# A change to a kernel

A Trainium2 kernel in raw Bass. Each change is traced through the code before it is run; then its result is given, and at the end why.

## The inputs

From the reference program:

~~~python
D_MODEL = 1024
BATCH = 1
SEQ = 256
DEPTH = 2
HEAD_DIM = 64
N_DIFF_HEADS = 4
DIFF_V_DIM = 2 * HEAD_DIM
N_FOX_HEADS = 8
D_DIFF_QK = N_DIFF_HEADS * HEAD_DIM
D_DIFF_OUT = N_DIFF_HEADS * DIFF_V_DIM
D_FOX = N_FOX_HEADS * HEAD_DIM
D_MIX = D_DIFF_OUT + D_FOX
D_IN = 4 * D_DIFF_QK + D_DIFF_OUT + 3 * D_FOX + N_FOX_HEADS
SPLIT_POINTS = (D_DIFF_QK, 2 * D_DIFF_QK, 3 * D_DIFF_QK, 4 * D_DIFF_QK,
                4 * D_DIFF_QK + D_DIFF_OUT,
                4 * D_DIFF_QK + D_DIFF_OUT + D_FOX,
                4 * D_DIFF_QK + D_DIFF_OUT + 2 * D_FOX,
                4 * D_DIFF_QK + D_DIFF_OUT + 3 * D_FOX)
ATTN_SCALE = 1.0 / math.sqrt(HEAD_DIM)
ROPE_DIM = HEAD_DIM // 4
ROPE_THETA = 500000.0
Q_BLOCK = 128
N_MEM = 256
MEM_HEADS = 4
MEM_HEAD_DIM = D_MODEL // MEM_HEADS
MEM_SCALE = 1.0 / math.sqrt(MEM_HEAD_DIM)
D_FF = 2816
N_EXPERTS = 8
TOP_K = 2
D_EXPERT = 3584
N_DENSE = (DEPTH + 1) // 2
N_MOE = DEPTH // 2
EPS = 1e-6
SUBLN_EPS = 1e-5
~~~

The reference program's inputs, by name, type and shape:

~~~text
x: float32 [1, 256, 1024]
mem: float32 [1, 256, 1024]
positions: int32 [1, 256]
norm_mix_g: float32 [2, 1024]
w_in: float32 [2, 1024, 3080]
lam_q1: float32 [2, 64]
lam_k1: float32 [2, 64]
lam_q2: float32 [2, 64]
lam_k2: float32 [2, 64]
diff_subln_g: float32 [2, 128]
fox_bias: float32 [2, 8]
w_out: float32 [2, 1024, 1024]
norm_mem_g: float32 [2, 1024]
mem_norm_g: float32 [2, 1024]
w_mq: float32 [2, 1024, 1024]
w_mkv: float32 [2, 1024, 2048]
w_mo: float32 [2, 1024, 1024]
norm_ffn_g: float32 [2, 1024]
w_ff1: float32 [1, 1024, 2816]
w_ff3: float32 [1, 1024, 2816]
w_ff2: float32 [1, 2816, 1024]
w_router: float32 [1, 1024, 8]
w_e1: float32 [1, 8, 1024, 3584]
w_e3: float32 [1, 8, 1024, 3584]
w_e2: float32 [1, 8, 3584, 1024]
final_norm_g: float32 [1024]
~~~

## The kernel

This version passes the check below. Parts that the changes do not touch are left out, as marked.

~~~python
from contextlib import ExitStack
import math
import numpy as np
import concourse.bass as bass
from concourse import mybir
from concourse.alu_op_type import AluOpType as ALU
F32 = mybir.dt.float32
F32R = mybir.dt.float32r
BF16 = mybir.dt.bfloat16
I32 = mybir.dt.int32
U32 = mybir.dt.uint32
ACT = mybir.ActivationFunctionType
AX = mybir.AxisListType
P = 128
SEQ, D = 256, 1024
TT = SEQ // P
KT = D // P
LAYERS = 2
HD = 64
N_DIFF, N_FOX = 4, 8
# ... lines 21 to 24 left out
C_VF = C_KF + N_FOX * HD
C_FL = C_VF + N_FOX * HD
D_IN = C_FL + N_FOX
ROPE_HALF = HD // 8
MEM_HEADS, MEM_HD = 4, 256
D_FF, D_EXP, N_EXP = 2816, 3584, 8
EPS, SUB_EPS = 1e-6, 1e-5
NEG = -1e30
COLS = 512
UNIT = 2048
RAW, SPLIT = 6, 3
U_IN, U_MKV, U_OUT, U_MQ, U_MO, U_FFN = 0, 12, 20, 24, 28, 32
FF_FULL = D_FF // COLS
U_DENSE = 6 * FF_FULL + 3
L_UNITS = U_FFN + U_DENSE
EXP_CH = D_EXP // COLS
E_UNITS = 6 * EXP_CH
M0 = L_UNITS + U_FFN
ITEMS = N_DIFF + N_FOX
MAPS = 2 * N_DIFF + N_FOX
N_FINAL, N_MEM = 3 * LAYERS, 3 * LAYERS + 1
SPAN = P + SEQ
# ... lines 47 to 58 left out
        h, which = m // 2, m % 2
# ... lines 60 to 62 left out
def trunk(nc, t, out):
    ctx = ExitStack()
    with ctx:
        def sb(name, shape, dt=F32, stack=ctx):
            return stack.enter_context(nc.sbuf_tensor(name, shape, dt))
        def sem(name):
            return ctx.enter_context(nc.semaphore(name))
# ... lines 70 to 76 left out
        junk = sb("junk", [P, D], BF16)
        gain = sb("gain", [P, 65])
# ... lines 79 to 83 left out
        sub_g = sb("sub_g", [P, LAYERS, P])
        fox_b = sb("fox_b", [P, LAYERS * N_FOX])
        eps_c = sb("eps_c", [P, 2])
        pos_i = sb("pos_i", [P, TT], I32)
        cs = sb("cs", [P, 2, TT, ROPE_HALF])
        small = sb("small", [P, 3, KT * 8])
# ... lines 90 to 92 left out
        sub = sb("sub", [P, 5, 8])
# ... lines 94 to 101 left out
        route = sb("route", [P, TT, 12, N_EXP + 2])
# ... lines 103 to 106 left out
        kv = sb("kv", [P, TT, 2 * D], stack=attn)
        qkt = sb("qkt", [P, 16, SEQ], stack=attn)
        decay = sb("decay", [P, N_FOX, SPAN], stack=attn)
        attn.close()
        ffn = ExitStack()
        gate = sb("gate", [P, TT, COLS], stack=ffn)
        g_hi = sb("g_hi", [P, 2, 4, SEQ], F32R, stack=ffn)
        g_lo = sb("g_lo", [P, 2, 4, SEQ], F32R, stack=ffn)
# ... lines 115 to 118 left out
        pick_t = sb("pick_t", [P, TT, P], stack=ffn)
# ... lines 120 to 123 left out
        mixed = proj[:, :, 0:D]
        mem_q = proj[:, :, D:2 * D]
        gain_rows = hn[0:64, 0, 0:P]
        ang = hn[:, 1, 0:256].rearrange("p (s k t i) -> p s k t i", s=8, k=2, t=TT)
        inv_f = hn[:, 1, 512:512 + ROPE_HALF]
        lam_v = kv[:, 0, D:D + 4 * LAYERS * HD].rearrange("p (v n) -> p v n", v=4)
# ... lines 130 to 138 left out
        ps = ctx.enter_context(nc.psum_tensor("ps", [P, 8, COLS], F32))
        def acc(pair):
            return ps[:, 2 * pair:2 * pair + 2, :]
        raw_landed = [sem(f"raw_landed{i}") for i in range(RAW)]
        hi_split, lo_split, unit_used = sem("hi_split"), sem("lo_split"), sem("unit_used")
        x_landed, mem_landed, out_landed = sem("x_landed"), sem("mem_landed"), sem("out_landed")
        const_landed, late_landed = sem("const_landed"), sem("late_landed")
        pool_made, final_step = sem("pool_made"), sem("final_step")
        gains_turned, gains_kept = sem("gains_turned"), sem("gains_kept")
# ... lines 148 to 154 stand in the diff
        acc_free = sem("acc_free")
        dve_step, act_step, pool_step = sem("dve_step"), sem("act_step"), sem("pool_step")
        fl_done, fl_neg, fl_ln, logf_ready = sem("fl_done"), sem("fl_neg"), sem("fl_ln"), sem("logf_ready")
        roped, qk_turned, qk_kept = sem("roped"), sem("qk_turned"), sem("qk_kept")
        cq_done, ck_done, ck_used = sem("cq_done"), sem("ck_done"), sem("ck_used")
        scored, masked, expd, weighed = sem("scored"), sem("masked"), sem("expd"), sem("weighed")
        p_turned, p_kept, pv_done, pv_taken = sem("p_turned"), sem("p_kept"), sem("pv_done"), sem("pv_taken")
        sub_est = sem("sub_est")
        mqk_turned, mqk_kept = sem("mqk_turned"), sem("mqk_kept")
        mscored, mmax, mexpd = sem("mscored"), sem("mmax"), sem("mexpd")
        mp_turned, mp_kept, mpv_done, mpv_taken = sem("mp_turned"), sem("mp_kept"), sem("mpv_done"), sem("mpv_taken")
# ... lines 166 to 169 left out
        e_silu, e_gated, e_turned = sem("e_silu"), sem("e_gated"), sem("e_turned")
        e_hi, e_lo, e_zeroed = sem("e_hi"), sem("e_lo"), sem("e_zeroed")
        pick_made, gathered, xe_hi_kept, xe_lo_kept = sem("pick_made"), sem("gathered"), sem("xe_hi_kept"), sem("xe_lo_kept")
        ye_done, ye_kept, scattered, pick_turned, pick_kept = (
            sem("ye_done"), sem("ye_kept"), sem("scattered"), sem("pick_turned"), sem("pick_kept"))
        summed, hn_gained = sem("summed"), sem("hn_gained")
        def halves(w):
            return w.rearrange("(u k p) n -> u p k n", k=4, p=P)
        w_in = [halves(t["w_in"][l]) for l in range(LAYERS)]
# ... lines 179 to 195 left out
        def _(sp):
            def load(n, src, view=slot4, more=0):
# ... lines 198 to 203 stand in the diff
                if l == 0:
# ... lines 205 to 210 stand in the diff
                            for u in range(2):
                                load(n0 + 2 * c + u, w_in[l][u, :, :, bass.ds((3 * i + c) * COLS, COLS)], more=6 * i)
# ... lines 213 to 216 left out
                if l == 0:
                    f0 = n0 + U_FFN
# ... lines 219 to 230 left out
            def experts(q0):
                with sp.Fori(0, N_EXP) as e:
                    q = E_UNITS * (e + q0)
                    for k in range(4):
                        load(M0 + k, (e1, e3)[k // 2][2 * e + k % 2, :, :, 0:COLS], more=q)
                    with sp.Fori(1, EXP_CH) as j:
                        for k in range(4):
                            load(M0 + 4 + k, (e1, e3)[k // 2][2 * e + k % 2, :, :, bass.ds(j * COLS, COLS)],
                                 more=q + 6 * (j - 1))
                        for u in range(2):
                            load(M0 + 8 + u, e2[2 * EXP_CH * e + 2 * (j - 1) + u], slot2, more=q + 6 * (j - 1))
                    for u in range(2):
                        load(M0 + 6 * EXP_CH - 2 + u, e2[2 * EXP_CH * e + 2 * (EXP_CH - 1) + u], slot2, more=q)
# ... lines 244 to 250 left out
        def _(pool):
            pool.memset(ident[:, :], 0.0).then_inc(pool_step, 1)
            pool.wait_ge(pool_step, 1)
# ... lines 254 to 270 stand in the diff
            pool.affine_select(out=tri[:, 0:P], in_=tri[:, 0:P], compare_op=ALU.is_ge, fill=0.0, base=0,
# ... lines 272 to 276 left out
                      allow_small_or_imprecise_dtypes=True).then_inc(pool_made, 1)
            pool.iota(eight[:, :], pattern=[[1, N_EXP]], base=0, channel_multiplier=0,
                      allow_small_or_imprecise_dtypes=True).then_inc(pool_made, 1)
            pool.wait_ge(ffn_added, 1)
            pool.dma_start(kv[:, :, 0:D], t["mem"][0].rearrange("(t p) n -> p t n", p=P)).then_inc(mem_landed, 16)
            pool.wait_ge(acc_free, 32)
            pool.dma_start(ffn_g[:, :], t["norm_ffn_g"][1].partition_broadcast(P)).then_inc(late_landed, 16)
            pool.dma_start(fin_g[:, :], t["final_norm_g"].partition_broadcast(P)).then_inc(late_landed, 16)
        @block.scalar
        def _(act):
            steps = [0]
            def link(ins):
                steps[0] += 1
                ins.then_inc(act_step, 1)
                act.wait_ge(act_step, steps[0])
            def split(n, more=0, turns=0):
                act.wait_ge(raw_landed[n % RAW], 16 * turns + 16 * (n // RAW + 1))
                if n >= SPLIT:
                    act.wait_ge(unit_used, more + (n - SPLIT + 1))
                act.activation(w_hi[:, n % SPLIT, :], raw[:, n % RAW, :], ACT.Copy).then_inc(hi_split, 1)
# ... lines 297 to 332 stand in the diff
                turn_hi(6 * l + 1, lambda k: 32 + 8 * l + k)
# ... lines 334 to 362 left out
                for s in range(ITEMS + 1):
# ... lines 364 to 370 left out
                    if s == N_DIFF + 1:
                        act.wait_ge(pv_taken, ITEMS * l + N_DIFF)
                        for i in range(N_DIFF):
                            for tt in range(TT):
                                ins = act.activation(junk[:, (2 * i + tt) * P:(2 * i + tt + 1) * P], mixed[:, tt, i * P:(i + 1) * P], ACT.Square,
                                                     accum_out=sub[:, 0, 2 * i + tt:2 * i + tt + 1])
                        link(ins)
# ... lines 378 to 387 stand in the diff
                                   ps[:, 6 + g % 2, :].rearrange("p (b n) -> p b n", b=2), ACT.Copy,
# ... lines 389 to 391 left out
                for s in range(MEM_HEADS + 1):
# ... lines 393 to 398 left out
                    if s >= 1:
                        act.wait_ge(mp_turned, MEM_HEADS * l + s)
                        if s >= 3:
# ... lines 402 to 409 stand in the diff
                    def silu(pair, used, wide=COLS):
                        act.wait_ge(unit_used, used)
# ... lines 412 to 415 left out
                    def keep_hi(pair, buf, want, blocks=4):
# ... lines 417 to 423 stand in the diff
                    keep_hi(0, 0, 1)
# ... lines 425 to 441 left out
            def keep_xe(q):
                for g in range(2):
                    act.wait_ge(gathered, q * 2 + (g + 1))
                    act.activation(xe_hi[:, 4 * g:4 * g + 4, :], ps[:, 5 + g, :].rearrange("p (k n) -> p k n", k=4),
                                   ACT.Copy).then_inc(xe_hi_kept, 1)
# ... lines 447 to 484 stand in the diff
                act.wait_ge(result_ready, tt + 1)
                act.dma_start(out[0, tt * P:(tt + 1) * P, :], result[:, tt, :]).then_inc(out_landed, 16)
        @block.vector
        def _(dve):
            steps = [0]
            def link(ins):
                steps[0] += 1
                ins.then_inc(dve_step, 1)
                dve.wait_ge(dve_step, steps[0])
            def split(n, more=0):
                dve.wait_ge(hi_split, more + (n + 1))
                dve.tensor_tensor(w_lo[:, n % SPLIT, :], raw[:, n % RAW, :], w_hi[:, n % SPLIT, :].bitcast(F32),
                                  ALU.subtract).then_inc(lo_split, 1)
# ... lines 498 to 505 stand in the diff
                                             scalar=gain[:, c:c + 1], in1=x_hi[:, k, :].bitcast(F32),
                                             op0=ALU.mult, op1=ALU.subtract).then_inc(lo_turned, 1)
            def refine(y, v, y0, tmp):
                link(dve.tensor_tensor(tmp, y0, y0, ALU.mult))
                link(dve.tensor_tensor(tmp, tmp, v, ALU.mult))
                link(dve.tensor_scalar(tmp, tmp, -0.5, 1.5, ALU.mult, ALU.add))
                link(dve.tensor_tensor(y, y0, tmp, ALU.mult))
# ... lines 513 to 515 left out
            def norm(number):
                dve.wait_ge(rs_est, number + 1)
# ... lines 518 to 536 stand in the diff
            link(ins)
# ... lines 538 to 542 left out
            for part in (PI_HI, PI_MID, PI_LO):
                link(dve.scalar_tensor_tensor(out=ang[:, 0, :, :, :], in0=ang[:, 3, :, :, :], scalar=-part,
# ... lines 545 to 550 stand in the diff
                    ins = dve.tensor_tensor_reduce(junk[:, (2 * i + l) * HD:(2 * i + l + 1) * HD],
                                                   a, b, 1.0, 0.0, ALU.mult, ALU.add, lam[:, 2 * i + l:2 * i + l + 1])
            ins.then_inc(dots_ready, 1)
            for l in range(LAYERS):
                ins = dve.tensor_scalar(sub_g[:, l, :], sub_g[:, l, :], 1.0 - lam_init(l), None, ALU.mult)
# ... lines 556 to 563 left out
            for l in range(LAYERS):
                n0 = l * L_UNITS
                a0 = 16 * l
                if l:
                    turn_lo(6 * l, lambda k: 8 * l + k)
# ... lines 569 to 575 stand in the diff
                ins.then_inc(source_ready, 1)
                with dve.Fori(0, 2) as i:
# ... lines 578 to 611 left out
                def evict(c, dst):
                    dve.wait_ge(unit_used, n0 + 2 * c + 2)
                    dve.tensor_copy(dst, acc(0)).then_inc(acc_free, 1)
# ... lines 615 to 645 left out
                def take_pv(i):
                    dve.wait_ge(pv_done, ITEMS * l + i + 1)
                    if i < N_DIFF:
                        dve.tensor_copy(mixed[:, :, i * P:(i + 1) * P],
                                        ps[:, 2 + i % 2, 0:2 * P].rearrange("p (t n) -> p t n", t=TT)).then_inc(pv_taken, 1)
                        return
                    f, m = i - N_DIFF, item_maps(i)[0]
                    for tt in range(TT):
# ... lines 654 to 659 stand in the diff
                for f in range(N_FOX):
                    dve.wait_ge(ck_done, N_FOX * l + f + 1)
# ... lines 662 to 664 left out
                    dve.scalar_tensor_tensor(out=decay[:, f, P:SPAN], in0=mask[:, P:SPAN], scalar=cq[:, 1, f:f + 1],
                                             in1=c, op0=ALU.add, op1=ALU.subtract).then_inc(ck_used, 1)
                splits(n0 + 17, n0 + 18)
# ... lines 668 to 709 stand in the diff
                        ins = dve.tensor_scalar(mem_q[:, tt, c * COLS:(c + 1) * COLS], acc(c)[:, tt, :],
                                                root(3 * l + 1, tt), None, ALU.mult)
                    ins.then_inc(acc_free, 1)
# ... lines 713 to 716 left out
                for s in range(MEM_HEADS + 2):
# ... lines 718 to 722 left out
                    if s >= 2:
# ... lines 724 to 726 left out
                        for tt in range(TT):
                            ins = dve.tensor_scalar(mixed[:, tt, i * MEM_HD:(i + 1) * MEM_HD],
                                                    ps[:, 2 + i % 2, tt * SEQ:(tt + 1) * SEQ], einv[:, i, tt:tt + 1],
# ... lines 730 to 743 stand in the diff
                    f0 = n0 + U_FFN
# ... lines 745 to 752 left out
                    def keep_lo(pair, buf, want, blocks=4):
                        dve.wait_ge(ghi_kept, want)
                        dve.tensor_tensor(g_lo[:, buf, 0:blocks, :],
                                          acc(pair).rearrange("p c (b n) -> p (c b) n", n=SEQ)[:, 0:blocks, :],
# ... lines 757 to 763 stand in the diff
                        for r in range(2):
# ... lines 765 to 825 left out
            def make_pick(e, q):
                for tt in range(TT):
                    ins = dve.tensor_scalar(pick[:, tt, :], slots[:, :], posm[:, tt, bass.ds(e, 1)], None, ALU.is_equal)
                ins.then_inc(pick_made, 1)
            def keep_xe(q):
                for g in range(2):
                    dve.wait_ge(xe_hi_kept, q * 2 + (g + 1))
                    dve.tensor_tensor(xe_lo[:, 4 * g:4 * g + 4, :], ps[:, 5 + g, :].rearrange("p (k n) -> p k n", k=4),
                                      xe_hi[:, 4 * g:4 * g + 4, :].bitcast(F32), ALU.subtract).then_inc(xe_lo_kept, 1)
            def accumulate(q, column):
                dve.wait_ge(scattered, q + 1)
                for n, bank in enumerate((5, 6, 7, 2)):
                    tt, c = n // 2, n % 2
                    r = h[:, tt, c * COLS:(c + 1) * COLS]
# ... lines 840 to 880 stand in the diff
                base = steps[0]
# ... lines 882 to 888 stand in the diff
            dve.wait_ge(rs_est, 7)
# ... lines 890 to 904 left out
        def _(pe):
            def mm3(o, xh, xl, wh, wl, first, last, **kw):
# ... lines 907 to 924 stand in the diff
                        for tt in range(TT):
                            c = (k % 2) * SEQ + tt * P
                            ins = pe.transpose(ps[:, 6 + g % 2, c:c + P], src[:, tt, k * P:(k + 1) * P], ident[:, :])
                    ins.then_inc(turned, 1)
            def unit(n, half, pair, tn=None, more=0):
                pe.wait_ge(lo_split, more + (n + 1))
                wh, wl = slot4(w_hi, n, SPLIT), slot4(w_lo, n, SPLIT)
                for k in range(4):
                    kt = 4 * half + k
                    if tn is not None:
                        pe.wait_ge(lo_turned, KT * tn + kt + 1)
                    for tt in range(TT):
                        ins = mm3(acc(pair)[:, tt, :], x_hi[:, kt, tt * P:(tt + 1) * P], x_lo[:, kt, tt * P:(tt + 1) * P],
                                  wh[:, k, :], wl[:, k, :], kt == 0, kt == KT - 1)
                ins.then_inc(unit_used, 1)
# ... lines 940 to 954 left out
            for l in range(LAYERS):
# ... lines 956 to 1035 left out
                for s in range(ITEMS + 2):
# ... lines 1037 to 1042 left out
                        nxt += 1
                    if 1 <= s <= ITEMS:
# ... lines 1045 to 1060 stand in the diff
                    if g == 4:
                        pe.wait_ge(acc_free, a0 + 14)
# ... lines 1063 to 1070 left out
                for s in range(MEM_HEADS + 2):
# ... lines 1072 to 1090 left out
                    if s >= 2:
# ... lines 1092 to 1095 left out
                        for tt in range(TT):
                            for b in range(2):
                                c = (2 * tt + b) * P
                                ins = pe.matmul(ps[:, 2 + i % 2, tt * SEQ:(tt + 1) * SEQ], mem_pt(i)[:, c:c + P],
# ... lines 1100 to 1113 stand in the diff
                            for tt in range(TT):
# ... lines 1115 to 1117 left out
                    def down(n, half, buf, more=0):
                        pe.wait_ge(lo_split, more + (n + 1))
                        wh, wl = slot2(w_hi, n, SPLIT), slot2(w_lo, n, SPLIT)
                        for k in range(2):
                            for tt in range(TT):
                                for c in range(2):
                                    b = 2 * half + k
                                    ins = mm3(ps[:, 4 + 2 * tt + c, :], g_hi[:, buf, b, tt * P:(tt + 1) * P],
# ... lines 1126 to 1133 stand in the diff
                        for r in range(2):
# ... lines 1135 to 1258 left out
~~~

## The check

Each version is built for the chip and then run in the instruction-level simulator with its race detector on. The run must end, and the outputs must be finite and agree with the reference within bounds. A version can fail by a data race, a semaphore race, a deadlock, NaN or inf, wrong values, a read of memory that it has not written, or a refusal by the build. The simulator fills memory that was never written with NaN and refuses most reads of bytes that still belong to an earlier tile.

## Change 1, to the kernel above

~~~diff
--- before.py
+++ after.py
@@ -148,7 +148,7 @@
         ang_ready, sin_ready = sem("ang_ready"), sem("sin_ready")
         dots_ready, lam_exp, small_split = sem("dots_ready"), sem("lam_exp"), sem("small_split")
         rs_est, source_ready, ffn_added = sem("rs_est"), sem("source_ready"), sem("ffn_added")
-        ident_made, gains_landed = sem("ident_made"), sem("gains_landed")
+        ident_made, gains_landed, pos_landed = sem("ident_made"), sem("gains_landed"), sem("pos_landed")
         ffn_rooted, hn_ready, result_ready = sem("ffn_rooted"), sem("hn_ready"), sem("result_ready")
         mem_est, mem_free = sem("mem_est"), sem("mem_free")
         turned, hi_turned, lo_turned = sem("turned"), sem("hi_turned"), sem("lo_turned")
@@ -198,6 +198,20 @@
                 if n >= RAW:
                     sp.wait_ge(lo_split, more + (n - RAW + 1))
                 sp.dma_start(view(raw, n, RAW), src).then_inc(raw_landed[n % RAW], 16)
+            def small_loads():
+                for i, v in enumerate(("lam_q1", "lam_k1", "lam_q2", "lam_k2")):
+                    sp.dma_start(lam_v[:, i, :], t[v].rearrange("l d -> (l d)").partition_broadcast(P)).then_inc(const_landed, 16)
+                sp.dma_start(sub_g[:, :, :], t["diff_subln_g"].partition_broadcast(P)).then_inc(const_landed, 16)
+                sp.dma_start(fox_b[:, :], t["fox_bias"].rearrange("l n -> (l n)").partition_broadcast(P)).then_inc(const_landed, 16)
+                for l in range(LAYERS):
+                    sp.dma_start(small[:, l, :].rearrange("p (k n) -> p k n", n=N_FOX),
+                                 t["w_in"][l].rearrange("(k p) n -> p k n", p=P)[:, :, C_FL:D_IN]).then_inc(const_landed, 16)
+                sp.dma_start(small[:, 2, :].rearrange("p (k n) -> p k n", n=N_EXP),
+                             t["w_router"][0].rearrange("(k p) n -> p k n", p=P)).then_inc(const_landed, 16)
+            gains = (t["norm_mix_g"], t["norm_mem_g"], t["mem_norm_g"], t["norm_ffn_g"])
+            for i, g in enumerate(gains):
+                sp.dma_start(gain_rows[16 * i:16 * i + 16, :],
+                             g.rearrange("l (k p) -> (l k) p", p=P)).then_inc(gains_landed, 16)
             sp.dma_start(h[:, :, :], t["x"][0].rearrange("(t p) n -> p t n", p=P)).then_inc(x_landed, 16)
             for l in range(LAYERS):
                 n0 = l * L_UNITS
@@ -205,6 +219,10 @@
                     for c in range(6):
                         for u in range(2):
                             load(n0 + 2 * c + u, w_in[l][u, :, :, c * COLS:(c + 1) * COLS])
+                            if (c, u) == (0, 1):
+                                small_loads()
+                            if (c, u) == (1, 0):
+                                sp.dma_start(kv[:, :, 0:D], t["mem"][0].rearrange("(t p) n -> p t n", p=P)).then_inc(mem_landed, 16)
                 else:
                     with sp.Fori(0, 2) as i:
                         for c in range(3):
@@ -254,17 +272,7 @@
             pool.affine_select(out=ident[:, :], in_=ident[:, :], compare_op=ALU.not_equal, fill=1.0, base=0,
                                pattern=[[-1, P]], channel_multiplier=1).then_inc(ident_made, 1)
             pool.dma_start(pos_i[:, :], t["positions"].rearrange("b (t p) -> p (b t)", p=P),
-                           allow_slow_non_contiguous=True).then_inc(const_landed, 16)
-            for i, v in enumerate(("lam_q1", "lam_k1", "lam_q2", "lam_k2")):
-                pool.dma_start(lam_v[:, i, :], t[v].rearrange("l d -> (l d)").partition_broadcast(P)).then_inc(const_landed, 16)
-            pool.dma_start(sub_g[:, :, :], t["diff_subln_g"].partition_broadcast(P)).then_inc(const_landed, 16)
-            pool.dma_start(fox_b[:, :], t["fox_bias"].rearrange("l n -> (l n)").partition_broadcast(P)).then_inc(const_landed, 16)
-            for l in range(LAYERS):
-                pool.dma_start(small[:, l, :].rearrange("p (k n) -> p k n", n=N_FOX),
-                               t["w_in"][l].rearrange("(k p) n -> p k n", p=P)[:, :, C_FL:D_IN]).then_inc(const_landed, 16)
-            pool.dma_start(small[:, 2, :].rearrange("p (k n) -> p k n", n=N_EXP),
-                           t["w_router"][0].rearrange("(k p) n -> p k n", p=P)).then_inc(const_landed, 16)
-            pool.dma_start(kv[:, :, 0:D], t["mem"][0].rearrange("(t p) n -> p t n", p=P)).then_inc(mem_landed, 16)
+                           allow_slow_non_contiguous=True).then_inc(pos_landed, 16)
             pool.memset(tri[:, :], 1.0).then_inc(pool_step, 1)
             pool.memset(mask[:, :], 0.0).then_inc(pool_step, 1)
             pool.wait_ge(pool_step, 3)
@@ -297,36 +305,40 @@
             def splits(a, b):
                 for n in range(a, b):
                     split(n)
-            def turn_hi(tn, columns):
-                for g in range(4):
+            def turn_hi(tn, columns, groups=range(4)):
+                for g in groups:
                     act.wait_ge(turned, 4 * tn + g + 1)
                     for k in (2 * g, 2 * g + 1):
                         c = columns(k)
                         act.activation(x_hi[:, k, :], ps[:, 6 + g % 2, (k % 2) * SEQ:(k % 2 + 1) * SEQ], ACT.Copy,
                                        scale=gain[:, c:c + 1]).then_inc(hi_turned, 1)
-            gains = (t["norm_mix_g"], t["norm_mem_g"], t["mem_norm_g"], t["norm_ffn_g"])
-            for i, g in enumerate(gains):
-                act.dma_start(gain_rows[16 * i:16 * i + 16, :],
-                              g.rearrange("l (k p) -> (l k) p", p=P)).then_inc(gains_landed, 16)
             def norm_stats(src, at, inc):
                 for tt in range(TT):
                     link(act.activation(junk[:, :], src[:, tt, 0:D], ACT.Square, accum_out=stat[:, at, tt:tt + 1]))
                 link(act.activation(stat[:, at, 2:4], stat[:, at, 0:2], ACT.Ln, scale=1.0 / D, bias=eps_c[:, 0:1]))
                 act.activation(stat[:, at, 4:6], stat[:, at, 2:4], ACT.Exp, scale=-0.5).then_inc(inc, 1)
+            def half_turns(tn, columns, b, more):
+                splits(b + 3, b + 5)
+                turn_hi(tn, columns, (0, 1))
+                splits(b + 5, b + 7)
+                turn_hi(tn, columns, (2, 3))
+                splits(b + 7, b + 7 + more)
             for l in range(LAYERS):
                 n0 = l * L_UNITS
                 if l == 0:
+                    act.wait_ge(ang_ready, 1)
+                    act.activation(cs[:, :, :, :], ang[:, 4, :, :, :], ACT.Sin).then_inc(sin_ready, 1)
                     act.wait_ge(gains_kept, 1)
                 turn_hi(6 * l, lambda k: 8 * l + k)
                 if l == 0:
-                    splits(n0, n0 + 3)
-                    act.wait_ge(ang_ready, 1)
-                    act.activation(cs[:, :, :, :], ang[:, 4, :, :, :], ACT.Sin).then_inc(sin_ready, 1)
+                    splits(n0, n0 + 1)
+                norm_stats(h, 3 * l, rs_est)
+                if l == 0:
+                    splits(n0 + 1, n0 + 3)
+                    act.wait_ge(mem_landed, 16)
+                    norm_stats(kv, N_MEM, mem_est)
                     act.wait_ge(dots_ready, 1)
                     act.activation(lam[:, 4:8], lam[:, 0:4], ACT.Exp).then_inc(lam_exp, 1)
-                    act.wait_ge(mem_landed, 16)
-                    norm_stats(kv, N_MEM, mem_est)
-                norm_stats(h, 3 * l, rs_est)
                 with act.Fori(0, 2) as i:
                     for k in range(6):
                         split(n0 + 3 + k, 6 * i, i)
@@ -378,10 +390,9 @@
                         link(act.activation(sub[:, 1, :], sub[:, 0, :], ACT.Ln, scale=1.0 / P, bias=eps_c[:, 1:2]))
                         act.activation(sub[:, 2, :], sub[:, 1, :], ACT.Exp, scale=-0.5).then_inc(sub_est, 1)
                 turn_hi(6 * l + 2, lambda k: 64)
-                splits(n0 + 23, n0 + 27)
-                turn_hi(6 * l + 3, lambda k: 16 + 8 * l + k)
+                half_turns(6 * l + 3, lambda k: 16 + 8 * l + k, n0 + U_OUT, 1)
                 norm_stats(h, 3 * l + 1, rs_est)
-                splits(n0 + 27, n0 + 31)
+                splits(n0 + 28, n0 + 31)
                 def keep_mqk(g):
                     act.wait_ge(mqk_turned, 8 * l + g + 1)
                     act.activation(qkt[:, 2 * g:2 * g + 2, :],
@@ -402,8 +413,7 @@
                             act.wait_ge(mpv_done, MEM_HEADS * l + s - 2)
                         act.activation(mem_pt(s - 1), ps[:, 6 + (s - 1) % 2, :], ACT.Copy).then_inc(mp_kept, 1)
                 turn_hi(6 * l + 4, lambda k: 64)
-                splits(n0 + 31, n0 + (35 if l == 0 else 32))
-                turn_hi(6 * l + 5, lambda k: 48 + 8 * l + k)
+                half_turns(6 * l + 5, lambda k: 48 + 8 * l + k, n0 + U_MO, 1 - l)
                 norm_stats(h, 3 * l + 2, rs_est)
                 if l == 0:
                     f0 = n0 + U_FFN
@@ -417,7 +427,6 @@
                         act.wait_ge(g_turned, want)
                         act.activation(g_hi[:, buf, 0:blocks, :], acc(pair).rearrange("p c (b n) -> p (c b) n", n=SEQ)[:, 0:blocks, :],
                                        ACT.Copy).then_inc(ghi_kept, 1)
-                    splits(f0 + 3, f0 + 4)
                     act.wait_ge(ffn_rooted, 1)
                     silu(0, f0 + 2)
                     splits(f0 + 4, f0 + 6)
@@ -447,38 +456,43 @@
             def keep_ye(q):
                 act.wait_ge(ye_done, q + 1)
                 act.activation(ye[:, :].rearrange("p (c n) -> p c n", c=2), ps[:, 2:4, :], ACT.Copy).then_inc(ye_kept, 1)
-            def experts(q0):
-                keep_xe(q0 + q0 // N_EXP)
-                with act.Fori(0, N_EXP) as e:
-                    q = e + q0
-                    more = E_UNITS * q
-                    def s(k, j=0):
-                        split(M0 + k, more + 6 * j, EXP_CH * q + j)
-                    s(0), s(1)
-                    keep_ye(q + q0 // N_EXP)
-                    s(2), s(3)
-                    act.wait_ge(unit_used, more + (M0 + 2))
+            def expert(q, b0, ahead=0):
+                more = E_UNITS * q
+                def s(k, j=0):
+                    split(M0 + k, more + 6 * j, EXP_CH * q + j)
+                for k in range(ahead, 2):
+                    s(k)
+                keep_ye(q + b0)
+                for k in range(max(ahead, 2), 4):
+                    s(k)
+                act.wait_ge(unit_used, more + (M0 + 2))
+                act.activation(gate[:, 0, :], ps[:, 0, :], ACT.Silu).then_inc(e_silu, 1)
+                s(4), s(5)
+                act.wait_ge(pick_turned, q + 1)
+                act.activation(pick_t[:, :, :], ps[:, 3, 0:SEQ].rearrange("p (t n) -> p t n", t=TT), ACT.Copy).then_inc(pick_kept, 1)
+                act.wait_ge(e_turned, EXP_CH * q + 1)
+                act.activation(g_hi[:, 0, :, 0:P], ps[:, 4, :].rearrange("p (b n) -> p b n", b=4), ACT.Copy).then_inc(e_hi, 1)
+                with act.Fori(0, EXP_CH - 1) as j:
+                    s(6, j), s(7, j)
+                    act.wait_ge(unit_used, more + 6 * j + (M0 + 6))
                     act.activation(gate[:, 0, :], ps[:, 0, :], ACT.Silu).then_inc(e_silu, 1)
-                    s(4), s(5)
-                    act.wait_ge(pick_turned, q + 1)
-                    act.activation(pick_t[:, :, :], ps[:, 3, 0:SEQ].rearrange("p (t n) -> p t n", t=TT), ACT.Copy).then_inc(pick_kept, 1)
-                    act.wait_ge(e_turned, EXP_CH * q + 1)
+                    for k in range(8, 12):
+                        s(k, j)
+                    act.wait_ge(e_turned, EXP_CH * q + j + 2)
                     act.activation(g_hi[:, 0, :, 0:P], ps[:, 4, :].rearrange("p (b n) -> p b n", b=4), ACT.Copy).then_inc(e_hi, 1)
-                    with act.Fori(0, EXP_CH - 1) as j:
-                        s(6, j), s(7, j)
-                        act.wait_ge(unit_used, more + 6 * j + (M0 + 6))
-                        act.activation(gate[:, 0, :], ps[:, 0, :], ACT.Silu).then_inc(e_silu, 1)
-                        for k in range(8, 12):
-                            s(k, j)
-                        act.wait_ge(e_turned, EXP_CH * q + j + 2)
-                        act.activation(g_hi[:, 0, :, 0:P], ps[:, 4, :].rearrange("p (b n) -> p b n", b=4), ACT.Copy).then_inc(e_hi, 1)
-                    keep_xe(q + q0 // N_EXP + 1)
-                keep_ye(q0 + N_EXP + q0 // N_EXP)
-            experts(0)
+                keep_xe(q + b0 + 1)
+            keep_xe(0)
+            expert(0, 0, ahead=3)
+            with act.Fori(1, N_EXP) as e:
+                expert(e, 0)
+            keep_ye(N_EXP)
             act.wait_ge(over_ready, 1)
             over = act.value_load(n_over[0:1, 0:1], min_val=0, max_val=SEQ)
             with act.If(over > 0):
-                experts(N_EXP)
+                keep_xe(N_EXP + 1)
+                with act.Fori(0, N_EXP) as e:
+                    expert(e + N_EXP, 1)
+                keep_ye(2 * N_EXP + 1)
             act.wait_ge(summed, 1)
             norm_stats(h, N_FINAL, rs_est)
             for tt in range(TT):
@@ -498,8 +512,8 @@
             def splits(a, b):
                 for n in range(a, b):
                     split(n)
-            def turn_lo(tn, columns):
-                for k in range(KT):
+            def turn_lo(tn, columns, tiles=range(KT)):
+                for k in tiles:
                     dve.wait_ge(hi_turned, KT * tn + k // 2 * 2 + 2)
                     c = columns(k)
                     dve.scalar_tensor_tensor(out=x_lo[:, k, :], in0=ps[:, 6 + k // 2 % 2, (k % 2) * SEQ:(k % 2 + 1) * SEQ],
@@ -518,19 +532,14 @@
                 rstd(number)
             def root(number, tt):
                 return stat[:, number, 6 + tt:7 + tt]
-            link(dve.memset(gain[:, 64:65], 1.0))
-            dve.wait_ge(gains_turned, 1)
-            dve.tensor_copy(gain[:, 0:64], ps[:, 0, 0:64]).then_inc(gains_kept, 1)
-            dve.wait_ge(gains_kept, 1)
-            turn_lo(0, lambda k: k)
-            splits(0, 3)
             for i in range(ROPE_HALF):
                 f = float(np.float32(500000.0) ** np.float32(-2.0 * i / (2 * ROPE_HALF)))
                 ins = dve.memset(inv_f[:, i:i + 1], f)
             dve.memset(eps_c[:, 0:1], EPS)
             dve.memset(eps_c[:, 1:2], SUB_EPS)
-            dve.memset(route[:, :, :, :], 0.0)
-            dve.wait_ge(const_landed, 16 * 10)
+            dve.memset(gain[:, 64:65], 1.0)
+            link(ins)
+            dve.wait_ge(pos_landed, 16)
             link(dve.tensor_copy(pos_f, pos_i[:, :]))
             for tt in range(TT):
                 ins = dve.tensor_scalar(ang[:, 0, 1, tt, :], inv_f, pos_f[:, tt:tt + 1], None, ALU.mult)
@@ -545,6 +554,15 @@
                                               in1=ang[:, 0, :, :, :], op0=ALU.mult, op1=ALU.add))
             link(dve.tensor_scalar(ang[:, 0, 0, :, :], ang[:, 0, 0, :, :], math.pi / 2, None, ALU.add))
             dve.tensor_scalar(ang[:, 4, :, :, :], ang[:, 0, :, :, :], SIN_MAX, -SIN_MAX, ALU.min, ALU.max).then_inc(ang_ready, 1)
+            link(dve.memset(route[:, :, :, :], 0.0))
+            dve.wait_ge(gains_turned, 1)
+            dve.tensor_copy(gain[:, 0:64], ps[:, 0, 0:64]).then_inc(gains_kept, 1)
+            dve.wait_ge(gains_kept, 1)
+            turn_lo(0, lambda k: k)
+            splits(0, 1)
+            norm(0)
+            splits(1, 3)
+            dve.wait_ge(const_landed, 16 * 9)
             for i in range(2):
                 for l in range(LAYERS):
                     a, b = lam_v[:, 2 * i, l * HD:(l + 1) * HD], lam_v[:, 2 * i + 1, l * HD:(l + 1) * HD]
@@ -569,7 +587,8 @@
                 if l == 0:
                     dve.wait_ge(mem_est, 1)
                     rstd(N_MEM)
-                norm(3 * l)
+                else:
+                    norm(3 * l)
                 dve.wait_ge(mem_landed, 16 * (l + 1))
                 for tt in range(TT):
                     ins = dve.tensor_scalar(hn[:, tt, :], kv[:, tt, 0:D], root(N_MEM, tt), None, ALU.mult)
@@ -654,6 +673,16 @@
                         ins = dve.tensor_scalar(mixed[:, tt, 2 * N_DIFF * HD + f * HD:2 * N_DIFF * HD + (f + 1) * HD],
                                                 ps[:, 2 + i % 2, tt * HD:(tt + 1) * HD], einv[:, m, tt:tt + 1], None, ALU.mult)
                     ins.then_inc(pv_taken, 1)
+                def norm_heads():
+                    dve.wait_ge(sub_est, l + 1)
+                    link(dve.tensor_scalar(sub[:, 1, :], sub[:, 0, :], 1.0 / P, SUB_EPS, ALU.mult, ALU.add))
+                    refine(sub[:, 4, :], sub[:, 1, :], sub[:, 2, :], sub[:, 3, :])
+                    for i in range(N_DIFF):
+                        for tt in range(TT):
+                            o = mixed[:, tt, i * P:(i + 1) * P]
+                            ins = dve.scalar_tensor_tensor(out=o, in0=o, scalar=sub[:, 4, 2 * i + tt:2 * i + tt + 1],
+                                                           in1=sub_g[:, l, :], op0=ALU.mult, op1=ALU.mult)
+                    ins.then_inc(source_ready, 1)
                 dve.wait_ge(pool_made, 5)
                 dve.wait_ge(cq_done, l + 1)
                 link(dve.tensor_copy(cq[:, :, :], ps[:, 4, 0:TT * N_FOX].rearrange("p (t n) -> p t n", t=TT)))
@@ -668,42 +697,41 @@
                 evict(7, kv[:, :, COLS:2 * COLS])
                 nxt = n0 + 18
                 for s in range(ITEMS + 2):
+                    if s == 2:
+                        evict(8, kv[:, :, 2 * COLS:3 * COLS])
+                    if 1 <= s <= N_DIFF:
+                        weigh(s - 1)
                     if s < ITEMS:
                         for m in item_maps(s):
                             mask_map(m)
                     if s < 5:
                         split(nxt)
                         nxt += 1
-                    if s >= 1 and s - 1 < ITEMS:
+                    if s == 5:
+                        evict(9, kv[:, :, 3 * COLS:4 * COLS])
+                    if N_DIFF < s <= ITEMS:
                         weigh(s - 1)
-                    if s == 2:
-                        evict(8, kv[:, :, 2 * COLS:3 * COLS])
-                    if s == 4:
-                        evict(9, kv[:, :, 3 * COLS:4 * COLS])
                     if s >= 2:
                         take_pv(s - 2)
-                dve.wait_ge(sub_est, l + 1)
-                link(dve.tensor_scalar(sub[:, 1, :], sub[:, 0, :], 1.0 / P, SUB_EPS, ALU.mult, ALU.add))
-                refine(sub[:, 4, :], sub[:, 1, :], sub[:, 2, :], sub[:, 3, :])
-                for i in range(N_DIFF):
-                    for tt in range(TT):
-                        o = mixed[:, tt, i * P:(i + 1) * P]
-                        ins = dve.scalar_tensor_tensor(out=o, in0=o, scalar=sub[:, 4, 2 * i + tt:2 * i + tt + 1],
-                                                       in1=sub_g[:, l, :], op0=ALU.mult, op1=ALU.mult)
-                ins.then_inc(source_ready, 1)
+                    if s == N_DIFF + 4:
+                        norm_heads()
                 turn_lo(6 * l + 2, lambda k: 64)
                 def add_chunk(c, unit):
                     dve.wait_ge(unit_used, unit + 1)
                     r = h[:, :, c * COLS:(c + 1) * COLS]
                     dve.tensor_tensor(r, r, acc(c % 2), ALU.add).then_inc(acc_free, 1)
-                splits(n0 + 23, n0 + 24)
-                add_chunk(0, n0 + U_OUT + 1)
-                splits(n0 + 24, n0 + 26)
-                add_chunk(1, n0 + U_OUT + 3)
-                splits(n0 + 26, n0 + 27)
-                turn_lo(6 * l + 3, lambda k: 16 + 8 * l + k)
+                def half_turns(tn, columns, b, more):
+                    splits(b + 3, b + 4)
+                    add_chunk(0, b + 1)
+                    splits(b + 4, b + 5)
+                    turn_lo(tn, columns, range(4))
+                    splits(b + 5, b + 6)
+                    add_chunk(1, b + 3)
+                    splits(b + 6, b + 7)
+                    turn_lo(tn, columns, range(4, 8))
+                    splits(b + 7, b + 7 + more)
+                half_turns(6 * l + 3, lambda k: 16 + 8 * l + k, n0 + U_OUT, 1)
                 norm(3 * l + 1)
-                splits(n0 + 27, n0 + 28)
                 def evict_q(c):
                     dve.wait_ge(unit_used, n0 + U_MQ + 2 * c + 2)
                     for tt in range(TT):
@@ -730,14 +758,7 @@
                                                     None, ALU.mult)
                         ins.then_inc(source_ready if i == MEM_HEADS - 1 else mpv_taken, 1)
                 turn_lo(6 * l + 4, lambda k: 64)
-                splits(n0 + 31, n0 + 32)
-                add_chunk(0, n0 + U_MO + 1)
-                if l == 0:
-                    splits(n0 + 32, n0 + 34)
-                add_chunk(1, n0 + U_MO + 3)
-                if l == 0:
-                    splits(n0 + 34, n0 + 35)
-                turn_lo(6 * l + 5, lambda k: 48 + 8 * l + k)
+                half_turns(6 * l + 5, lambda k: 48 + 8 * l + k, n0 + U_MO, 1 - l)
                 norm(3 * l + 2)
                 if l == 0:
                     dve.sem_inc(ffn_rooted, 1)
@@ -757,7 +778,7 @@
                                           g_hi[:, buf, 0:blocks, :].bitcast(F32), ALU.subtract).then_inc(glo_kept, 1)
                     dve.wait_ge(lo_turned, KT * (6 * l + 6))
                     dve.memset(ps[:, 4:8, :], 0.0).then_inc(out_zeroed, 1)
-                    splits(f0 + 3, f0 + 6)
+                    splits(f0 + 4, f0 + 6)
                     gated_chunk(1, f0 + 4, 1)
                     keep_lo(0, 0, 1)
                     with dve.Fori(0, (FF_FULL - 1) // 2) as i:
@@ -840,41 +861,40 @@
                     ins = dve.scalar_tensor_tensor(out=r, in0=ps[:, bank, :], scalar=comb[:, tt, bass.ds(column, 1)],
                                                    in1=r, op0=ALU.mult, op1=ALU.add)
                 return ins
-            def experts(q0):
-                b0 = q0 // N_EXP
-                make_pick(0, 0)
-                keep_xe(q0 + b0)
-                with dve.Fori(0, N_EXP) as e:
-                    q = e + q0
-                    more = E_UNITS * q
-                    for k in range(6):
-                        split(M0 + k, more)
-                    dve.wait_ge(e_silu, EXP_CH * q + 1)
-                    dve.wait_ge(unit_used, more + (M0 + 4))
+            def expert(e, q0, b0, ahead=0):
+                q = e + q0
+                more = E_UNITS * q
+                for k in range(ahead, 6):
+                    split(M0 + k, more)
+                dve.wait_ge(e_silu, EXP_CH * q + 1)
+                dve.wait_ge(unit_used, more + (M0 + 4))
+                dve.tensor_tensor(gate[:, 0, :], ps[:, 1, :], gate[:, 0, :], ALU.mult).then_inc(e_gated, 1)
+                accumulate(q + b0, e).then_inc(hn_gained, 1)
+                dve.wait_ge(pick_turned, q + 1)
+                make_pick(e + 1, q + 1)
+                dve.wait_ge(pick_kept, q + 1)
+                dve.wait_ge(hn_gained, q + b0 + 1)
+                dve.memset(ps[:, 2:4, :], 0.0).then_inc(e_zeroed, 1)
+                dve.wait_ge(e_hi, EXP_CH * q + 1)
+                dve.tensor_tensor(g_lo[:, 0, :, 0:P], ps[:, 4, :].rearrange("p (b n) -> p b n", b=4),
+                                  g_hi[:, 0, :, 0:P].bitcast(F32), ALU.subtract).then_inc(e_lo, 1)
+                with dve.Fori(0, EXP_CH - 1) as j:
+                    for k in range(6, 10):
+                        split(M0 + k, more + 6 * j)
+                    dve.wait_ge(e_silu, EXP_CH * q + j + 2)
+                    dve.wait_ge(unit_used, more + 6 * j + (M0 + 8))
                     dve.tensor_tensor(gate[:, 0, :], ps[:, 1, :], gate[:, 0, :], ALU.mult).then_inc(e_gated, 1)
-                    accumulate(q + b0, e).then_inc(hn_gained, 1)
-                    dve.wait_ge(pick_turned, q + 1)
-                    make_pick(e + 1, q + 1)
-                    dve.wait_ge(pick_kept, q + 1)
-                    dve.wait_ge(hn_gained, q + b0 + 1)
-                    dve.memset(ps[:, 2:4, :], 0.0).then_inc(e_zeroed, 1)
-                    dve.wait_ge(e_hi, EXP_CH * q + 1)
+                    for k in range(10, 12):
+                        split(M0 + k, more + 6 * j)
+                    dve.wait_ge(e_hi, EXP_CH * q + j + 2)
                     dve.tensor_tensor(g_lo[:, 0, :, 0:P], ps[:, 4, :].rearrange("p (b n) -> p b n", b=4),
                                       g_hi[:, 0, :, 0:P].bitcast(F32), ALU.subtract).then_inc(e_lo, 1)
-                    with dve.Fori(0, EXP_CH - 1) as j:
-                        for k in range(6, 10):
-                            split(M0 + k, more + 6 * j)
-                        dve.wait_ge(e_silu, EXP_CH * q + j + 2)
-                        dve.wait_ge(unit_used, more + 6 * j + (M0 + 8))
-                        dve.tensor_tensor(gate[:, 0, :], ps[:, 1, :], gate[:, 0, :], ALU.mult).then_inc(e_gated, 1)
-                        for k in range(10, 12):
-                            split(M0 + k, more + 6 * j)
-                        dve.wait_ge(e_hi, EXP_CH * q + j + 2)
-                        dve.tensor_tensor(g_lo[:, 0, :, 0:P], ps[:, 4, :].rearrange("p (b n) -> p b n", b=4),
-                                          g_hi[:, 0, :, 0:P].bitcast(F32), ALU.subtract).then_inc(e_lo, 1)
-                    keep_xe(q + b0 + 1)
-                return b0
-            experts(0)
+                keep_xe(q + b0 + 1)
+            make_pick(0, 0)
+            keep_xe(0)
+            expert(0, 0, 0, ahead=3)
+            with dve.Fori(1, N_EXP) as e:
+                expert(e, 0, 0)
             link(accumulate(N_EXP, N_EXP))
             over = dve.value_load(n_over[0:1, 0:1], min_val=0, max_val=SEQ)
             with dve.If(over > 0):
@@ -882,7 +902,10 @@
                 link(dve.tensor_scalar(posm[:, :, 0:8], posm[:, :, 0:8], -float(P), None, ALU.add))
                 dve.memset(pick_t[:, :, :], 0.0).then_inc(comb_ready, 1)
                 dve.memset(ps[:, 2:4, :], 0.0).then_inc(comb_ready, 1)
-                experts(N_EXP)
+                make_pick(0, N_EXP)
+                keep_xe(N_EXP + 1)
+                with dve.Fori(0, N_EXP) as e:
+                    expert(e, N_EXP, 1)
                 link(accumulate(2 * N_EXP + 1, N_EXP))
                 steps[0] = base
             dve.sem_inc(summed, 1)
@@ -907,18 +930,24 @@
                 pe.matmul(o, xh, wh, start=first, stop=False, **kw)
                 pe.matmul(o, xh, wl, start=False, stop=False, **kw)
                 return pe.matmul(o, xl, wh, start=False, stop=last, **kw)
-            def turn(tn):
+            def turn(tn, groups=range(4)):
                 l, which = tn // 6, tn % 6
                 src = (h, hn, mixed, h, mixed, h)[which]
-                if which in (1, 2, 4):
-                    pe.wait_ge(source_ready, 3 * l + (1, 2, 4).index(which) + 1)
+                if which in (1, 2):
+                    pe.wait_ge(source_ready, 3 * l + which)
                 elif tn == 0:
                     pe.wait_ge(x_landed, 16)
                 elif which == 0:
                     pe.wait_ge(ffn_added, 1)
-                for g in range(4):
+                for g in groups:
                     if which in (3, 5) and g % 2 == 0:
                         pe.wait_ge(acc_free, 16 * l + (11 if which == 3 else 15) + g // 2)
+                    if which == 2 and g >= 2:
+                        pe.wait_ge(pv_taken, ITEMS * l + N_DIFF + 4 * (g - 1))
+                    if which == 4 and g < 3:
+                        pe.wait_ge(mpv_taken, (MEM_HEADS - 1) * l + g + 1)
+                    if which == 4 and g == 3:
+                        pe.wait_ge(source_ready, 3 * l + 3)
                     if g >= 2:
                         pe.wait_ge(lo_turned, KT * tn + 2 * (g - 2) + 2)
                     for k in (2 * g, 2 * g + 1):
@@ -1045,16 +1074,22 @@
                         turn_p(s - 1)
                     if s >= 2:
                         pv(s - 2)
+                def half_turns(tn, b, after=True):
+                    unit(b, 0, 0, tn=tn - 1)
+                    unit(b + 1, 1, 0, tn=tn - 1)
+                    unit(b + 2, 0, 1)
+                    turn(tn, (0, 1))
+                    unit(b + 3, 1, 1)
+                    if after:
+                        unit(b + 4, 0, 0, tn=tn)
+                    turn(tn, (2, 3))
+                    if after:
+                        unit(b + 5, 1, 0, tn=tn)
                 turn(6 * l + 2)
                 pe.wait_ge(acc_free, a0 + 10)
-                for c in range(2):
-                    for u in range(2):
-                        unit(n0 + U_OUT + 2 * c + u, u, c, tn=6 * l + 2 if c == 0 else None)
-                turn(6 * l + 3)
-                pe.wait_ge(acc_free, a0 + 12)
-                for c in range(2):
-                    for u in range(2):
-                        unit(n0 + U_MQ + 2 * c + u, u, c, tn=6 * l + 3 if c == 0 else None)
+                half_turns(6 * l + 3, n0 + U_OUT)
+                unit(n0 + U_MQ + 2, 0, 1)
+                unit(n0 + U_MQ + 3, 1, 1)
                 for g in range(8):
                     if g >= 2:
                         pe.wait_ge(mqk_kept, 8 * l + g - 1)
@@ -1100,14 +1135,9 @@
                                                 kv[:, b, D + i * MEM_HD:D + (i + 1) * MEM_HD], start=b == 0, stop=b == 1)
                         ins.then_inc(mpv_done, 1)
                 turn(6 * l + 4)
-                for c in range(2):
-                    for u in range(2):
-                        unit(n0 + U_MO + 2 * c + u, u, c, tn=6 * l + 4 if c == 0 else None)
-                turn(6 * l + 5)
+                half_turns(6 * l + 5, n0 + U_MO, after=l == 0)
                 if l == 0:
                     f0 = n0 + U_FFN
-                    pe.wait_ge(acc_free, a0 + 16)
-                    pe.wait_ge(lo_turned, KT * (6 * l + 6))
                     def turn_g(pair, want, blocks=4):
                         pe.wait_ge(gated, want)
                         for b in range(blocks):
@@ -1126,8 +1156,8 @@
                                               g_lo[:, buf, b, tt * P:(tt + 1) * P], wh[:, k, c * COLS:(c + 1) * COLS],
                                               wl[:, k, c * COLS:(c + 1) * COLS], False, False, skip_group_check=True)
                         ins.then_inc(unit_used, 1)
-                    for k in range(4):
-                        unit(f0 + k, k % 2, k // 2)
+                    unit(f0 + 2, 0, 1)
+                    unit(f0 + 3, 1, 1)
                     turn_g(0, 1)
                     pe.wait_ge(out_zeroed, 1)
                     with pe.Fori(0, (FF_FULL - 1) // 2) as i:
~~~

### Trace

1. The hunks in order.
 - Semaphores: `pos_landed` is added.
 - SP: gain rows, nine small loads and the first `mem` load move onto this queue (hn, lam_v, sub_g, fox_b, small, kv).
 - Pool: the nine small loads and the first `mem` load go; `pos_i` signals `pos_landed`.
 - ACT: `groups` argument on `turn_hi`; Sin first; `norm_stats(h,0)` after unit 0; `half_turns`; `expert` with `ahead`.
 - DVE: `tiles` argument on `turn_lo`; set-up reordered; `norm(0)` hoisted; `norm_heads` at s==8; weigh/mask/evict reordered; `half_turns`; `expert`.
 - PE: `turn` takes groups with finer waits (`pv_taken`, `mpv_taken`); `half_turns`; the FFN opening keeps only units f0+2 and f0+3.

2. Set-up loads. Do the counts fit? `small_loads` makes 4+1+1+2+1 = 9 increments of 16, and DVE waits `16 * 9`, the full total, so no partial count can satisfy it. `pos_landed` has one DMA and a wait of 16. `gains_landed` still gets four. `mem_landed` gets its first 16 from SP and its second from Pool after `ffn_added`, so the wait `16 * (l + 1)` meets one DMA at a time. `kv[:, :, 0:D]` and `lam_v` (from column D) are disjoint. No cast or accumulate is involved, so by the Trainium skill's DMA page SP may issue them. The inserted DMAs lie among units 0 to 5, where `load` does not wait for `lo_split`, so SP cannot block there.

3. DVE set-up. `link(ins)` attaches to the last `inv_f` memset although two `eps_c` memsets and one of `gain[:, 64:65]` follow it. Is `eps_c` read too early? ACT first waits `ang_ready` and `gains_kept`, both on later DVE instructions; the skill describes VectorE as strict FIFO with a drain between operations, and those increments follow several linked DVE steps. `inv_f` itself, read next by DVE, is covered by the link. `gain[:, 64:65]` is first read at turn 2. Closed.

4. Set-up cycle? DVE computes `ang`, signals, waits `gains_turned`, copies, signals `gains_kept`. ACT waits `ang_ready`, does Sin, waits `gains_kept`, then turn 0, split 0, `norm_stats(h,0)`, splits 1 and 2, mem statistics, `dots_ready`. DVE does `turn_lo(0)`, split 0, `norm(0)` (rs_est 1), splits 1 and 2, constants, `dots_ready`, then `mem_est`. Every wait is for something earlier on the other queue. For l==0 `norm(0)` is not repeated; the else branch keeps `norm(3)`. Ang in `hn[:, 1]` is overwritten only after `mem_est`, which ACT issues after Sin.

5. Attention order on DVE. At s=1, `weigh(0)` needs exponentials of item 0, which need the masks from s=0. At s=4, `weigh(3)` needs the masks from s=3. No forward wait appears. `evict(8)` at s=2 waits `unit_used` n0+18; unit n0+17 was split before the loop, so its weights need nothing from DVE at s=2. `evict(9)` at s=5 waits n0+20, and its acc_free is needed for `a0 + 10` after the loop. The bodies of `weigh`, `mask_map` and PE's unit placement are left out, so a buffer that relied on mask(s) before weigh(s-1) cannot be examined.

6. `norm_heads` at s=8. ACT's square at s=5 waits for four `pv_taken`; `take_pv(3)` on DVE runs at s=5. `sub_est` therefore arrives without anything from s=8. It writes mixed columns 0 to 511, while later `take_pv` writes 512 onwards.
 PE turn 2: groups 0 and 1 wait `source_ready` 3l+2, as `3 * l + which` gives for which=2. Group 2 waits pv_taken 12l+8 (fox heads 0 to 3, columns 512 to 767); group 3 waits 12l+12. Both match the data. All twelve are taken before unit n0+22 writes banks 2 and 3.

7. Turn 4. `mpv_taken` rises three times per layer; group g<3 waits 3l+g+1 for columns 256g onwards, written by item g. Group 3 waits `source_ready` 3l+3, item 3's increment. Right, and banks 2/3 are free before the MO units.

8. `half_turns`, b=20 in layer 0. PE: units 20, 21, 22, turn groups 0 and 1, unit 23, unit 24, groups 2 and 3, unit 25. ACT: splits 23 and 24, groups 0 and 1, 25 and 26, groups 2 and 3, 27. DVE: split 23, add 0, split 24, tiles 0 to 3, split 25, add 1, split 26, tiles 4 to 7, split 27.
 - ACT split n needs n-2 units used: 24 needs unit 21; 26 needs unit 23, which needs only lo split 23; 27 needs unit 24, which needs lo split 24 and tiles 0 to 3. All are available.
 - Group 0 waits acc_free 11 (add 0 after ten evicts), group 2 waits 12.
 - Unit 25 needs lo split 25, which DVE issues before add 1.
 No cycle.

9. Are x_hi/x_lo overwritten while read? Groups 0 and 1 replace tiles 0 to 3; their last old reader is unit 22, issued before the turn, and the skill says matmuls complete in program order. Unit 23 reads tiles 4 to 7. Groups 2 and 3 replace those after unit 23. Unit 24 reads new tiles 0 to 3 behind `lo_turned` waits. Unit 24 restarts banks 0 and 1 after acc_free 11, add 0's read. Unit 26 uses banks 2 and 3 after acc_free 12. Turn banks 6 and 7 were emptied, since units 20 and 21 waited for all eight `lo_turned`. Add 1 writes h columns 512 onwards while groups 0 and 1 read below 512.

10. b=28. For l=0, more=1 splits up to n0+35 = f0+3, and both engines resume at f0+4. PE runs units 32 and 33 inside, then f0+2 and f0+3 on pair 1; acc_free 16 was met at group 2 and all `lo_turned` by unit 33. The removed PE waits are thus covered.
 For l=1, more=0 splits n0+31 to n0+34, the last three being M0, M0+1, M0+2, exactly `ahead=3`. Split M0+2 needs units through n0+31 only, which PE issues before groups 2 and 3. SP's loads of M0 onward depend on earlier lo splits.

11. Experts. With ahead=3, ACT runs `range(3, 2)` (empty), keeps ye, then split 3; DVE splits 3 to 5. With ahead=0 both match the old order. `keep_xe` indices are 0, then q+1, then 9; `keep_ye` ends at 8 and 17, as the old formulas give. `Fori(1, N_EXP)` gives q from 1 to 7; a middle trip q=4 uses more=4·E_UNITS and turns 4·EXP_CH, as before. `make_pick(0, N_EXP)` differs only in an unused argument. Integer columns with `bass.ds` were already used by `make_pick(0, 0)` and `accumulate(N_EXP, N_EXP)`.

12. Nothing printed fails. The riskiest access is turn groups 0 and 1 reading h while add 1 is pending, closed by `pe.wait_ge(acc_free, 16 * l + (11 if which == 3 else 15) + g // 2)` and the disjoint column halves. The residual doubt is the unseen weigh/mask buffering. The forecast is a pass.

Verdict before the run: it passes the check (chance of passing: 82 in 100).

### Result

The version failed with a data race.

~~~text
RaceCondition: Single-core race (core 0)
WRITE(junk) without proper synchronization with prior op WRITE(junk) which is Activation instruction #17, but this WRITE is only synchronized with Activation instructions through #16.
Prior Instruction I-624 : ACT Activation wait:S[mem_landed]>=16 out=[dt.bfloat16@junk_set:[[1024, 128], [1, 1024]], dt.float32@stat_set+56:[[64, 128], [1, 1]]] in=[dt.float32@kv_set:[[4096, 128], [1, 1024]], 0, 1, 0] func=ActivationFunctionType.Square  update:S[act_step]++1
Current Instruction I-1888 : DVE TENSOR_TENSOR_REDUCE wait:S[const_landed]>=144 out=[dt.bfloat16@junk_set:[[1024, 128], [1, 64]], dt.float32@lam_set:[[8, 128], [1, 1]]] in=[dt.float32@kv_set+1024:[[4096, 128], [1, 64]], dt.float32@kv_set+1152:[[4096, 128], [1, 64]], 0, 1] isa_opcode=174 verify=True op_name=TENSOR_TENSOR_REDUCE rd1_en=True subdim=0 shape=CustomDveShape.TTSS imm2=0.0 row=1 perf_max=0 stateful=False 
~~~

## Trying a fix

The message names two writes of `junk`. The prior one, I-624, is Activation instruction #17: the first Square of `norm_stats(kv, N_MEM, mem_est)`, issued behind `mem_landed` >= 16. The current one, I-1888, is DVE's `tensor_tensor_reduce` behind `const_landed` >= 144. ACT's order is Sin 1, `turn_hi` 2-9, split 0 as 10, `norm_stats(h, 0)` 11-14, splits 1 and 2 as 15 and 16. DVE's `split(2)` waits for the third `hi_split`, hence "through #16". The change moved the mem statistics above ACT's wait for `dots_ready`, which had put DVE's products first. A repair must give these writes separate bytes or order them. Restoring `dots_ready` and the lambda Exp before the mem statistics does so with an existing semaphore. A `mem_est` wait before the products would also serve, but would tie them to the mem load.

~~~diff
--- before.py
+++ after.py
@@ -336,8 +336,8 @@
                 if l == 0:
                     splits(n0 + 1, n0 + 3)
+                    act.wait_ge(dots_ready, 1)
+                    act.activation(lam[:, 4:8], lam[:, 0:4], ACT.Exp).then_inc(lam_exp, 1)
                     act.wait_ge(mem_landed, 16)
                     norm_stats(kv, N_MEM, mem_est)
-                    act.wait_ge(dots_ready, 1)
-                    act.activation(lam[:, 4:8], lam[:, 0:4], ACT.Exp).then_inc(lam_exp, 1)
                 with act.Fori(0, 2) as i:
                     for k in range(6):
~~~

The mem Squares now follow `dots_ready`, and the products follow the h Squares through `rs_est` in `norm(0)`, so both pairs of `junk` writes are ordered. No cycle arises: before `dots_ready` DVE needs from ACT only turn 0, splits 0 to 2 and `rs_est`, all issued earlier. No count changes. The remaining risk is a second fault behind this early one, in the reordered attention loop or the half turns, whose bodies are partly left out. Chance of passing: 82 in 100.

The patched version stopped with an error in the simulator.

~~~text
RuntimeError: Attempt to update semaphore #110 mem_landed in software dma but it must start at 0 and instead its value is 16
~~~

### A second try, on top of the first

The first fault is gone: no race on `junk` is reported, and another that it hid now shows. The message refuses a software DMA's update of `mem_landed`, which must start at 0 there and holds 16. The 16 comes from the load of `mem` that change 1 moved to `sp.dma_start`. The refused update belongs to the second load, `pool.dma_start(kv[:, :, 0:D], ...)` behind `ffn_added`, which stayed on Pool and goes through software descriptors. Before the change both loads were Pool's, so its first update found 0. One semaphore per issuing kind is needed. Giving the second load its own keeps the first on SP; moving the second to SP would hold the weight loads at `ffn_added`. DVE's `16 * (l + 1)` becomes 16 on each layer's semaphore. `pos_landed` and `late_landed` are Pool's alone, while `const_landed` and `gains_landed` are SP's.

~~~diff
--- before.py
+++ after.py
@@ -151,5 +151,5 @@
         ident_made, gains_landed, pos_landed = sem("ident_made"), sem("gains_landed"), sem("pos_landed")
         ffn_rooted, hn_ready, result_ready = sem("ffn_rooted"), sem("hn_ready"), sem("result_ready")
-        mem_est, mem_free = sem("mem_est"), sem("mem_free")
+        mem_est, mem_free, mem_again = sem("mem_est"), sem("mem_free"), sem("mem_again")
         turned, hi_turned, lo_turned = sem("turned"), sem("hi_turned"), sem("lo_turned")
         acc_free = sem("acc_free")
@@ -287,5 +287,5 @@
                       allow_small_or_imprecise_dtypes=True).then_inc(pool_made, 1)
             pool.wait_ge(ffn_added, 1)
-            pool.dma_start(kv[:, :, 0:D], t["mem"][0].rearrange("(t p) n -> p t n", p=P)).then_inc(mem_landed, 16)
+            pool.dma_start(kv[:, :, 0:D], t["mem"][0].rearrange("(t p) n -> p t n", p=P)).then_inc(mem_again, 16)
             pool.wait_ge(acc_free, 32)
             pool.dma_start(ffn_g[:, :], t["norm_ffn_g"][1].partition_broadcast(P)).then_inc(late_landed, 16)
@@ -590,5 +590,5 @@
                 else:
                     norm(3 * l)
-                dve.wait_ge(mem_landed, 16 * (l + 1))
+                dve.wait_ge((mem_landed, mem_again)[l], 16)
                 for tt in range(TT):
                     ins = dve.tensor_scalar(hn[:, tt, :], kv[:, tt, 0:D], root(N_MEM, tt), None, ALU.mult)
~~~

Pool's second load now starts its own semaphore at 0, and every printed wait asks for exactly the one DMA that feeds it. Pool still waits for `ffn_added`, so the old `kv` rows are done with. The cost is one more semaphore. A wait for 32 on `mem_landed` in a left-out line would never end, though none is likely. Faults in layer 1 or in the experts may still be hidden. Chance of passing: 83 in 100.

The patched version passed the check.

The pass confirms both repairs together: ordered `junk` writes, and a semaphore of its own for Pool's load. The run of the first patch had already shown the race gone. The patch cures both faults; it was not run on a chip. It gives up the mem statistics' place ahead of `dots_ready`. A separate dump for DVE's products would have kept it. That no left-out line waits for 32 on `mem_landed` was a guess, which the pass bears out.

## Why change 1 failed

The rule for the first fault is that two engines' writes of the same bytes need an order, even where the bytes are scratch. In the passing kernel `act.wait_ge(dots_ready, 1)` stood ahead of both `norm_stats` calls and gave it. No printed line reads `junk`, and the sums go to `lam` and `stat`, so on a chip only dead bytes would be disturbed (not run).

The second rule concerns `mem_landed`: a semaphore that a software DMA updates has to be at 0 at that queue's first use. The Trainium skill's page on DMA bandwidth and descriptors likewise asks for a dedicated semaphore that is 0 at its first DMA use. One issuing queue for both loads of `mem` used to satisfy this; moving only the first load to SP ended it.

The trace in hindsight. Step 4 went wrong. It says "Every wait is for something earlier on the other queue", which tests for deadlock only. For buffers it looked at `ang` and `hn`, and did not ask what else the moved statistics write. Step 1 shows the same gap: among ACT's changes it lists neither the move of the mem statistics nor `junk`, which they write.

Step 2 missed the second fault. It saw that `mem_landed` "gets its first 16 from SP and its second from Pool", and checked only that the counts meet the waits. It did not ask what value Pool's first update would find.

Step 12's "Nothing printed fails" is false, since both writes of `junk` and both increments of `mem_landed` are printed. It also named the wrong riskiest access; the `h` reads it chose are kept apart by `acc_free` and the column halves. The recounts of nine small loads in step 2, of `acc_free` 11 and 12 in step 8, and of `acc_free` 16 and `ahead=3` in step 10 hold.

To carry over. When a block moves ahead of a wait, list every output of the block, dump tiles included, and for each find the other engine's accesses which that wait used to order. An acyclic wait order shows no deadlock; it does not show that shared scratch is safe. When a DMA moves to another queue, check who else increments its semaphore and what value each queue's first update finds.
